# A change to a kernel

A Trainium2 kernel in raw Bass. Each change is traced through the code before it is run; then its result is given, and at the end why.

## The inputs

From the reference program:

~~~python
D_MODEL = 1024
BATCH = 1
SEQ = 512
DEPTH = 1
HG_HEADS = 4
HG_HEAD_K = 128
HG_HEAD_V = 128
HG_KEY = HG_HEADS * HG_HEAD_K
HG_VAL = HG_HEADS * HG_HEAD_V
GLA_HEADS = 4
GLA_HEAD_K = 64
GLA_HEAD_V = 128
GLA_KEY = GLA_HEADS * GLA_HEAD_K
GLA_VAL = GLA_HEADS * GLA_HEAD_V
GLA_GATE_RANK = 16
GLA_GATE_NORMALIZER = 16.0
MIX_WIDTH = HG_VAL + GLA_VAL
IN_SPLITS = (HG_KEY, HG_KEY, HG_VAL, HG_VAL, GLA_KEY, GLA_KEY, GLA_VAL, GLA_GATE_RANK, GLA_VAL)
IN_WIDTH = sum(IN_SPLITS)
CHUNK = 64
PEER_HEADS = 8
PEER_N_KEYS = 128
PEER_N_EXPERTS = PEER_N_KEYS * PEER_N_KEYS
PEER_QUERY_DIM = 256
PEER_HALF = PEER_QUERY_DIM // 2
PEER_TOPK = 16
PEER_BLOCK = 128
EPS = 1e-6
D_MIX = D_MODEL
HEAD_DIM = 64
RET_WIDTH = D_MIX // 2
SB_WIDTH = D_MIX - RET_WIDTH
N_RET_HEADS = RET_WIDTH // HEAD_DIM
N_SB_HEADS = SB_WIDTH // HEAD_DIM
RET_CHUNK = 128
SB_BLOCK = 128
ROPE_BASE = 10000.0
IN_COLS = 4 * RET_WIDTH + 3 * SB_WIDTH
N_KEYS = 128
N_EXPERTS = N_KEYS * N_KEYS
def setup_inputs(seed=0):
    out = dict(first_inputs(seed))
    for name, value in second_inputs(seed + 1).items():
        if name != "x":
            out[name + "_2"] = value
    return out
def setup_inputs(seed=0):
    import zlib
    import numpy as np
    out = dict(_drawn_inputs(seed))
    spreads = {}
    factors = {'hg_lower_logits': 3.486,
     'hg_norm_g': 2.736,
     'sb_q_gain_2': 2.977,
     'sb_k_gain_2': 3.081,
     'gla_norm_g': 3.164,
     'norm2_g': 2.691}
    for name, (base, spread) in spreads.items():
        noise = np.random.default_rng([zlib.crc32(name.encode()), seed]).standard_normal(out[name].shape)
        drawn = base * np.exp(spread * noise) if base else spread * noise
        out[name] = __import__('jax').numpy.asarray(drawn.astype(out[name].dtype))
    for name, factor in factors.items():
        out[name] = (out[name] * factor).astype(out[name].dtype)
    return out
~~~

## The kernel

This version passes the check below. Parts that the changes do not touch are left out, as marked.

~~~python
from contextlib import ExitStack
import numpy as np
import concourse.bass as bass
from concourse import mybir
F32 = mybir.dt.float32
BF16 = mybir.dt.bfloat16
U32 = mybir.dt.uint32
I32 = mybir.dt.int32
ALU = mybir.AluOpType
ACT = mybir.ActivationFunctionType
AX_X = mybir.AxisListType.X
P = 128
D = 1024
KC = D // P
SEQ = 512
NT = SEQ // P
SEC = 512
CHUNK = 64
EPS = 1e-6
NH, TOPK, NKEY = 8, 16, 128
SLOTS = NH * TOPK
GATHERED = (0, 1)
# ... lines 23 to 39 left out
EARLY_HEADS = 6
GROUPS = SLOTS // RING
IN_TILE = (64, 32, 16, 8, 4, 2, 1)
# ... lines 43 to 48 stand in the diff
def constants():
    j, i = np.meshgrid(np.arange(P), np.arange(P), indexing="ij")
    levels = [((j // s) % 2 == 0) & (i // s == j // s + 1) for s in IN_TILE] + [i == j]
    rel = np.arange(SEQ)[None, :] - np.arange(P)[:, None]
# ... lines 53 to 71 left out
    return sum(by_scalar(a, b) for a in range(QUARTERS) for b in range(BATCHES)) * layer \
# ... lines 73 to 96 left out
def unit_table():
    short = [FIRST_UNITS + (e + 1) * SHORT_UNITS // (EARLY - AHEAD) for e in range(EARLY - AHEAD)]
    done, table = 0.0, []
# ... lines 100 to 113 left out
CHUNKS = 7 * NT
# ... lines 115 to 122 left out
def bank_of(n):
    return 0 if ALONE <= n < CHUNKS else n % 2
def uses(b, n):
    return sum(bank_of(m) == b for m in range(n))
# ... lines 127 to 132 left out
        self.eng, self.sem, self.n = eng, sem, 0
# ... lines 134 to 141 left out
    def next(self, sem, by=1):
        self.n[sem.name] = self.n.get(sem.name, 0) + by
        self.eng.wait_ge(sem, self.n[sem.name])
def build(nc, a, out, mod_dram, x_dram, two_pi):
    with ExitStack() as ctx:
        def sb(name, cols, dt=F32):
            return ctx.enter_context(nc.sbuf_tensor(name, [P, cols], dt))[:, :]
        def sem(name):
            return ctx.enter_context(nc.semaphore(name))
        psum = ctx.enter_context(nc.psum_tensor("psum", [P, 8 * 512], F32))[:, :]
        ps = [psum[:, n * 512:(n + 1) * 512] for n in range(8)]
        x = sb("x", NT * D).rearrange("p (t d) -> p t d", t=NT)
        hn = sb("hn", NT * D).rearrange("p (t d) -> p t d", t=NT)
        hT_ = sb("hT", NT * D)
        hT = hT_.rearrange("p (k n) -> p k n", k=KC)
        w_ = sb("w", 2 * KC * SEC)
        wsec = [w_[:, s * KC * SEC:(s + 1) * KC * SEC].rearrange("p (k n) -> p k n", k=KC) for s in range(2)]
        big = sb("big", 64 * 256)
        wsec.append(big[:, 48 * 256:64 * 256].rearrange("p (k n) -> p k n", k=KC))
        modm = sb("mod", 6 * D)
        mod = modm.rearrange("p (r d) -> p r d", r=6)
        rows = sb("rows", 3 * D).rearrange("p (r d) -> p r d", r=3)
        tmp = sb("tmp", 12 * 256 + 128)
        srow = sb("srow", 1024)
# ... lines 166 to 171 stand in the diff
        qT = part(big, 0, 12).rearrange("p (g n) -> p g n", g=6)
        kT = part(big, 12, 12).rearrange("p (g n) -> p g n", g=6)
        cum = part(big, 24, 12).rearrange("p (g n) -> p g n", g=6)
        v1 = part(big, 36, 16).rearrange("p (m t n) -> p m t n", m=2, t=NT)
# ... lines 176 to 182 stand in the diff
        w_low = rows[:, 2, 0:KC * 16].rearrange("p (k n) -> p k n", k=KC)
        w_up = rows[0:16, 2, 256:512]
        tot = part(small, 0, 0.1875)
        offs = part(rows[:, 2, :], 2, 0.5625).rearrange("p (l g c) -> p l g c", l=3, g=6)
        among, causal = lev_[:, 0:7 * P].bitcast(I32), lev_[:, 7 * P:8 * P]
        keysT = part(big, 32, 8).rearrange("p (m n) -> p m n", m=16)
        qst = [part(big, 40 + 2 * b, 2) for b in range(2)]
        hn_, x_ = [v.rearrange("p t d -> p (t d)") for v in (hn, x)]
# ... lines 191 to 235 left out
        g_part_ = part(tmp, 5, 1.5, BF16)
        g_part = g_part_.rearrange("p (r t) -> p r t", r=3)
        gate = part(tmp, 6.5, 2)
# ... lines 239 to 244 stand in the diff
        dec = [part(big, 56 + 2 * b, 2) for b in range(2)]
        sin = part(big, 60, 0.5).rearrange("p (t n) -> p t n", t=NT)
        nsin = part(big, 60.5, 0.5).rearrange("p (t n) -> p t n", t=NT)
        cos = part(big, 61, 0.5).rearrange("p (t n) -> p t n", t=NT)
        ang = part(big, 61.5, 0.5).rearrange("p (t n) -> p t n", t=NT)
        turn = part(big, 62, 0.5).rearrange("p (t n) -> p t n", t=NT)
        rt = [part(tmp, 2 * n, 2) for n in range(2)]
        sq = part(tmp, 4, 2)
# ... lines 253 to 259 stand in the diff
        stick_sq = [part(tmp, 8 + b, 1) for b in range(2)]
        ss_sticks = small[:, 160:192]
        pos = small[:, 200:204].bitcast(I32)
# ... lines 263 to 265 left out
        ss = small[:, 0:32]
# ... lines 267 to 269 left out
        nt_ = small[:, 128:160]
        a8, g8, c8 = [[small[:, n + RING * b:n + RING * (b + 1)] for b in range(2)] for n in (160, 168, 176)]
        ccol = sb("ccol", 64)
        lb = sb("lb", 64)
        lb3 = lb[:, 0:24].rearrange("p (r h) -> p r h", r=6)
# ... lines 275 to 281 stand in the diff
        bp = [part(big, 9.5, 0.5, U32)] + [part(top_, 2 + 0.5 * (b % 2), 0.5, U32) for b in (0, 1, 0)]
        gT = part(top_, 3, 1)
# ... lines 284 to 290 stand in the diff
        def ada_bank(n):
            return ps[1] if n == ADA_LAST else ps[7]
        ones = sb("ones", P)
# ... lines 294 to 302 left out
        row_in = sem("rows_landed")
        w_landed = [sem(f"w_landed{s}") for s in range(3)]
        dec_in = [sem(f"decay_landed{s}") for s in range(2)]
# ... lines 306 to 309 left out
        pj_free = [sem(f"projection_read{b}") for b in range(2)]
        tr_done = sem("transposed")
        tr_free = [sem(f"transposed_read{b}") for b in range(2)]
        src_ready = sem("to_transpose")
        ss_done = sem("squares_ready")
        heads_summed = sem("squares_of_head_summed")
# ... lines 316 to 318 left out
        dve_to_act = sem("dve_to_act")
# ... lines 320 to 327 left out
        pv_done = sem("values_summed")
        pv_used = sem("values_read")
# ... lines 330 to 336 left out
        u_free, v_free = sem("u_slots_free"), sem("v_slots_free")
# ... lines 338 to 342 left out
        mod_in, gate_in = sem("modulation_landed"), sem("last_gate_landed")
        z_done = sem("sticks_scored")
# ... lines 345 to 347 left out
        ar_done = sem("stick_logs_summed")
        w_exp = sem("weights_raised")
        w_added = sem("own_logs_added")
# ... lines 351 to 356 stand in the diff
        picks_copied = sem("dense_picks_copied")
        x_stored, x_back, gathered_x_back = sem("x_stored"), sem("x_back"), sem("gathered_x_back")
        ub_in = [sem(f"u_block_landed{b}") for b in range(UV)]
# ... lines 360 to 375 left out
        for first in (9, 26):
            slot_of[first:first + 8] = [(2, 1 - slot_of[first - 1], slot_of[first - 1])[n % 3] for n in range(8)]
        def tr_bank(n):
            return ps[(6 if 24 <= n < 28 else 2) + n % 2]
# ... lines 380 to 389 left out
        def _(sp):
# ... lines 391 to 407 left out
            def set_x_aside(layer):
                sp.wait_ge(src_ready, 12 if layer == 0 else 40)
                for t in range(NT):
                    sp.dma_start(x_dram[t * P:(t + 1) * P, :], x[:, t, :]).then_inc(x_stored, 16)
            def expert_blocks(layer):
                for e in range(UV, EARLY + UV):
                    first_block(layer, e)
                for e in range(NKEY):
# ... lines 416 to 428 left out
                    if layer == 0 and e in MOD_BACK:
                        r = MOD_BACK[e]
                        sp.wait_ge(blk_done, NKEY)
                        sp.wait_ge(top_ready, len(GATHERED))
                        row = a["norm1_gain_2"] if r == 5 else mod_dram[0, r * D:(r + 1) * D]
                        sp.dma_start(mod[:, r, :], row.partition_broadcast(P)).then_inc(first_in, 16)
            for t in range(NT):
                sp.dma_start(x[:, t, :], a["x"][t * P:(t + 1) * P, :]).then_inc(x_in, 16)
            sp.dma_start(rows[:, 0, :], a["norm1_g"].partition_broadcast(P)).then_inc(gain_in, 16)
# ... lines 438 to 453 left out
            sp.dma_start(srow[:, 0:128], a["hg_norm_g"].partition_broadcast(P)).then_inc(cst_in, 16)
            sp.dma_start(srow[:, 128:256], a["gla_norm_g"].partition_broadcast(P)).then_inc(cst_in, 16)
# ... lines 456 to 466 left out
            sp.wait_ge(src_ready, NT)
# ... lines 468 to 476 left out
            sp.dma_start(rows[:, 1, :], a["norm2_g"].partition_broadcast(P)).then_inc(row_in, 16)
            for n in range(5, 8):
                load_section(n)
            sp.wait_ge(pv_done, 7)
            for t in range(2):
                sp.dma_start(x[:, t, :], a["x"][t * P:(t + 1) * P, :]).then_inc(x_again[0], 16)
            sp.wait_ge(pv_done, 8)
# ... lines 484 to 486 left out
            sp.wait_ge(pv_used, 8)
# ... lines 488 to 490 left out
            sp.dma_start(rows[:, 2, :], a["norm_f_g"].partition_broadcast(P)).then_inc(keys_in, 16)
# ... lines 492 to 500 left out
            sp.wait_ge(u_free, len(GATHERED) * SLOTS)
            load_section(17)
            sp.wait_ge(v_free, len(GATHERED) * SLOTS)
            load_section(18)
            sp.wait_ge(blk_summed, NKEY)
            sp.dma_start(rows[:, 1, :], a["norm2_gain_2"].partition_broadcast(P)).then_inc(row_in, 16)
            sp.dma_start(srow[:, 0:512], a["ret_norm_gain_2"].partition_broadcast(P)).then_inc(row_in, 16)
            sp.dma_start(srow[:, 512:576], a["sb_q_gain_2"].partition_broadcast(P)).then_inc(row_in, 16)
            sp.dma_start(srow[:, 576:640], a["sb_k_gain_2"].partition_broadcast(P)).then_inc(row_in, 16)
            sp.dma_start(srow[:, 640:704], a["sb_out_gain_2"].partition_broadcast(P)).then_inc(row_in, 16)
            sp.dma_start(lev_[:, 0:3 * P], a["c_sticks"]).then_inc(row_in, 16)
            sp.wait_ge(src_ready, 16)
            sp.dma_start(rows[:, 2, :], mod_dram[0, 5 * D:].partition_broadcast(P)).then_inc(gate_in, 16)
            for n in range(19, 24):
                load_section(n)
            for h in range(8):
                if h >= 2:
                    sp.wait_ge(wt_ready, NT * (h - 1))
                else:
                    sp.wait_ge(blk_ready, NKEY)
                sp.dma_start(dec[h % 2], a["c_decay"][h]).then_inc(dec_in[h % 2], 16)
                if h == 1:
# ... lines 523 to 530 stand in the diff
            load_section(28)
            set_x_aside(1)
            for e in range(UV):
# ... lines 534 to 541 left out
            for n, t in enumerate(DENSE):
                for c in range(2):
                    cs = slice(c * SEC, (c + 1) * SEC)
                    sp.wait_ge(out_ready, len(GATHERED) + 2 * n + c + 1)
                    sp.dma_start(out[t * P:(t + 1) * P, cs], x[:, t, cs]).then_inc(out_done, 16)
            sp.wait_ge(out_done, 16 * (len(GATHERED) + 2 * len(DENSE)))
        @block.tensor
        def _(pe):
            seen = Seen(pe)
            n_out, n_tr, n_sec = [0], [0], [0]
            def next_bank():
# ... lines 553 to 555 left out
                if uses(b, n):
                    pe.wait_ge(pj_free[b], uses(b, n))
# ... lines 558 to 570 left out
            def transpose4(blocks):
                n = n_tr[0]
                n_tr[0] += 1
                if n >= 2:
                    pe.wait_ge(tr_free[n % 2], n // 2)
                for b, s in enumerate(blocks):
                    last = nc.tensor.transpose(tr_bank(n)[:, b * P:(b + 1) * P], s, ident)
                last.then_inc(tr_done, 1)
            def transposes_read():
                for b in range(2):
                    pe.wait_ge(tr_free[b], (n_tr[0] + 1 - b) // 2)
# ... lines 582 to 589 left out
            def mixed_to_queries():
                base = n_tr[0] // 2
# ... lines 592 to 602 left out
                def turned_so_far(tiles):
                    for b in range(2):
                        pe.wait_ge(tr_free[b], base + tiles)
# ... lines 606 to 786 left out
            def values(h, st, v_of, width, first=False, bank=ps[0]):
                if not first:
                    seen.next(pv_used)
                for t in range(NT):
                    for j in range(t + 1):
                        last = nc.tensor.matmul(bank[:, t * width:(t + 1) * width], st[:, j, t * P:(t + 1) * P], v_of(j),
                                                start=j == 0, stop=j == t)
                last.then_inc(pv_done, 1)
# ... lines 795 to 801 left out
            full, heads = slice(0, P), [slice(0, 64), slice(64, P)]
            of_group = [(g, full) for g in range(4)] + [(4 + n // 2, heads[n % 2]) for n in range(4)]
            pe.wait_ge(pj_free[1], uses(1, ALONE))
# ... lines 805 to 872 left out
            project_and_turn(behind_first=turn_one)
            project_and_turn(behind_first=turn_one)
            project_tokens(behind_first=turn_one)
# ... lines 876 to 909 stand in the diff
                    if m >= 2:
# ... lines 911 to 920 stand in the diff
                        sums = key_sums[h % 2][:, 0, :] if j == 1 else key_sums[h % 2][:, 1:3, :]
                        last = nc.tensor.matmul(bank[:, 2 * P:SEQ - j * P], sticks[:, 1, :], sums, start=False, stop=True)
# ... lines 923 to 928 stand in the diff
            queries(1)
            first_experts(1)
            dense_experts(1)
        @block.scalar
        def _(act):
            seen, step, steps, root_step = Seen(act), Chain(act, c_act), Chain(act, c_spread), Chain(act, c_root)
            n_out, n_tr = [0], [0]
# ... lines 936 to 942 left out
            def turned(dst):
                n = n_tr[0]
                n_tr[0] += 1
                act.wait_ge(tr_done, n + 1)
                nc.scalar.activation(dst, tr_bank(n).rearrange("p (c n) -> p c n", c=4), ACT.Copy).then_inc(tr_free[n % 2], 1)
            def turned_keys(t):
                n = n_tr[0]
                n_tr[0] += 1
                act.wait_ge(tr_done, n + 1)
                bank = tr_bank(n).rearrange("p (c n) -> p c n", c=4)
                nc.scalar.activation(skT[0:64, :, t * P:(t + 1) * P], bank[0:64], ACT.Copy)
                nc.scalar.activation(sk_odd[64:P, :, t * P:(t + 1) * P], bank[64:P], ACT.Copy).then_inc(tr_free[n % 2], 1)
# ... lines 955 to 964 left out
            def squares(t):
                nc.scalar.activation(hn[:, t, :], x[:, t, :], ACT.Square, accum_out=ss[:, t:t + 1]).then_inc(ss_done, 1)
            def head_out(h, width, at, done, square=None, summed=0, of=ps[0]):
                act.wait_ge(pv_done, done)
                bank = of[:, 0:NT * width].rearrange("p (t n) -> p t n", t=NT)
                last = nc.scalar.activation(hn[:, :, at + h * width:at + (h + 1) * width], bank, ACT.Copy)
                if square is not None:
                    if summed:
                        act.wait_ge(heads_summed, summed)
                    last = nc.scalar.activation(square.rearrange("p (t n) -> p t n", t=NT), bank, ACT.Square)
                last.then_inc(pv_used, 1)
# ... lines 976 to 986 left out
            def take(i):
# ... lines 988 to 995 left out
                elif s == 3:
                    dst = qT[:, 4 + c, :] if c < 2 else kT[:, 2 + c, :]
# ... lines 998 to 1005 left out
            def modulation(n):
# ... lines 1007 to 1011 left out
                nc.scalar.activation(mod_row, ada_bank(n)[0:1, :], ACT.Copy).then_inc(ada_copied, 1)
# ... lines 1013 to 1028 left out
            for i in range(ALONE + 2):
                take(i)
                if i == 1:
                    seen.next(low_done)
                    nc.scalar.activation(glow, ps[4][0:16, :], ACT.Copy).then_inc(low_copied, 1)
# ... lines 1034 to 1048 left out
            for h in range(8):
                act.wait_ge(far_done, h + 1)
                if h >= 2:
                    act.wait_ge(pv_done, h - 1)
                st = near[h % 2]
                nc.scalar.activation(st[:, 0:2, 256:512], ps[2].rearrange("p (j n) -> p j n", j=2), ACT.Copy)
                nc.scalar.activation(st[:, 0, P:2 * P], ps[3][:, 0:P], ACT.Copy)
                nc.scalar.activation(st[:, 2, 3 * P:4 * P], ps[3][:, P:2 * P], ACT.Copy).then_inc(far_copied, 1)
                if h == 0:
                    modulation(ADA_LAST)
                g = {0: 1, 1: 2, 2: 3, 3: 4, 5: 5}.get(h, 0)
                if h == 6:
# ... lines 1061 to 1066 stand in the diff
                    take(i)
                if g:
                    exponentials(g, 2)
                if h >= 1:
                    head_out(h - 1, P, 0, h, wide_sq, h - 1, ps[1])
# ... lines 1072 to 1076 left out
            def mixed_to_queries(layer):
                def tile_squares(t, outputs=2):
                    skip(outputs)
                    for b in range(2):
                        act.wait_ge(pj_free[b], uses(b, n_out[0]))
# ... lines 1082 to 1098 left out
            act.wait_ge(pv_used, 8)
            mixed_to_queries(0)
            def queries(layer):
                for m in range(33):
                    if m < 32:
# ... lines 1104 to 1106 left out
                        nc.scalar.activation(qst[m % 2][:, 0:2 * P], bank[:, 0:2 * P], ACT.Copy).then_inc(free, 1)
# ... lines 1108 to 1123 left out
            def copy_picks(layer, n):
# ... lines 1125 to 1128 left out
                nc.scalar.activation(gT[:, cols], ps[6 + n][:, 2 * P:3 * P], ACT.Copy).then_inc(picks_copied, 1)
            def block_gelu(layer, e):
# ... lines 1131 to 1134 left out
                nc.scalar.activation(zg(e), ps[4 + e % 2][:, 0:ND], ACT.Gelu).then_inc(blk_gelu, 1)
# ... lines 1136 to 1146 left out
            def copy_gates(layer, q, m):
# ... lines 1148 to 1150 left out
                nc.scalar.activation(gates[q % 2][:, :, 2 * m:2 * m + 2, :],
                                     ps[6 + m % 2].rearrange("p (j i a) -> p a j i", a=QA, i=8), ACT.Copy).then_inc(ga_copied, 1)
# ... lines 1153 to 1217 left out
            def tile_out(dst, t):
                bank, free = projected()
                nc.scalar.activation(dst[:, t, :], bank, ACT.Copy).then_inc(free, 1)
# ... lines 1221 to 1250 left out
            def turned_queries(t):
                turned(sqT[:, :, t * P:(t + 1) * P])
            for turned_heads in (turned_queries, turned_keys):
                for t in range(NT):
                    bank, free = projected()
                    nc.scalar.activation(sq, bank, ACT.Square).then_inc(ss_done, 1)
                    root(8)
# ... lines 1258 to 1299 stand in the diff
            dense_acts(1)
        @block.vector
        def _(dve):
            seen, step, chosen = Seen(dve), Chain(dve, c_dve), Chain(dve, c_top)
            picks, spreads = Chain(dve, c_picks), Chain(dve, c_first)
            n_out = [0]
            tt, ts, stt = nc.vector.tensor_tensor, nc.vector.tensor_scalar, nc.vector.scalar_tensor_tensor
            def spread(v, shape):
                while len(v.shape) < len(shape):
                    v = v.unsqueeze(len(v.shape))
                return v.to_broadcast(shape)
# ... lines 1311 to 1318 left out
            def rstd(n, count, at=0, sums=ss):
                c = slice(at, at + n)
                ts(var[:, c], sums[:, c], 1.0 / count, EPS, ALU.mult, ALU.add).then_inc(var_ready, 1)
# ... lines 1322 to 1327 left out
            def normed_tile(t, gain, shift=None):
# ... lines 1329 to 1332 left out
                last.then_inc(src_ready, 1)
# ... lines 1334 to 1338 left out
            nc.vector.memset(ones, 1.0).then_inc(dve_to_act, 1)
            for t in (2, 3):
                dve.wait_ge(x_in, 16 * NT)
                nc.vector.tensor_tensor_reduce(out=hn[:, t, :], in0=x[:, t, :], in1=x[:, t, :], scale=1.0, scalar=0.0,
                                               op0=ALU.mult, op1=ALU.add, accum_out=ss[:, t:t + 1]).then_inc(ss_done, 1)
# ... lines 1344 to 1350 left out
            tt(lb3[:, 1, :], lb3[:, 1, :], lb3[:, 2, :], ALU.subtract).then_inc(dve_to_act, 1)
# ... lines 1352 to 1373 left out
            def forget(c):
                n = NT + c
                dve.wait_ge(pj_free[n % 2], uses(n % 2, n + 1))
                step(ts(cum[:, c, :], kT[:, c, :], lb3[:, 5, c:c + 1], lb3[:, 4, c:c + 1], ALU.mult, ALU.add))
                ts(kT[:, c, :], cum[:, c, :], -1.0, 1.0, ALU.mult, ALU.add).then_inc(dve_to_act, 1)
# ... lines 1379 to 1484 left out
            def by_head(v, n, width):
                return v.rearrange("p (h n) -> p h n", n=width), [P, n, width]
# ... lines 1487 to 1786 left out
            def add_rows(layer, g):
# ... lines 1788 to 1794 left out
                for b in range(RING):
# ... lines 1796 to 1802 left out
                    last.then_inc(v_free, 1)
                    dve.wait_ge(v_free, n + 1)
# ... lines 1805 to 1826 left out
            def rotated(t):
                nonlocal n_rt
                bank, free, count = projected()
                if n_rt >= 2:
                    dve.wait_ge(tr_done, 32 + n_rt - 1)
                if n_rt:
                    dve.wait_ge(src_ready, 4 * NT + n_rt)
# ... lines 1834 to 1841 left out
                tt(r, r, t3, ALU.add).then_inc(src_ready, 1)
            skip(2 * NT)
            dve.wait_ge(row_in, 16 * 7)
            step(ts(srow[:, 512:576], srow[:, 512:576], 64 ** -0.5, None, ALU.mult))
            step(nc.vector.tensor_copy(ident16, ident))
            ts(later_keys, sticks[:, 2, :], 2.0 ** 100, -2.0 ** 100, ALU.mult, ALU.add).then_inc(later_ready, 1)
            for m in range(2):
                for t in range(NT):
# ... lines 1850 to 1853 left out
                    if n_rt >= 2:
                        dve.wait_ge(tr_done, 32 + n_rt - 1)
                    dve.wait_ge(src_ready, 4 * NT + n_rt)
                    r = rt[n_rt % 2]
                    n_rt += 1
                    r3, shape = by_head(r, 8, 64)
                    tt(r3, by_head(bank, 8, 64)[0], spread(rs[:, 0:8], shape), ALU.mult).then_inc(free, 1)
                    dve.wait_ge(free, count)
                    g = srow[:, 512 + 64 * m:576 + 64 * m].unsqueeze(1).to_broadcast(shape)
                    tt(r3, r3, g, ALU.mult).then_inc(src_ready, 1)
            for m in range(2):
# ... lines 1865 to 1910 stand in the diff
                    wd = SEQ - j * P
# ... lines 1912 to 1919 stand in the diff
                        stick_squares(m // NT - 2)
                if n < STICKS:
                    h, j = n // NT, NT - 1 - n % NT
                    wd = SEQ - j * P
                    dve.wait_ge(ln_ready, n + 1)
                    if j == NT - 1:
# ... lines 1926 to 1939 stand in the diff
                step(tt(sh, sh, spread(rs[:, 8 * t:8 * t + 8], sshape), ALU.mult))
                tt(sh, sh, srow[:, 640:704].unsqueeze(1).to_broadcast(sshape), ALU.mult).then_inc(src_ready, 1)
            for t, s in OUT_ORDER:
                bank, free, count = projected()
                cs = slice(s * SEC, (s + 1) * SEC)
                step(tt(t3, bank, mod[:, 2, cs], ALU.mult))
# ... lines 1946 to 1953 left out
        def _(pool):
# ... lines 1955 to 1965 left out
            for layer in range(2):
                for n in range(4 * GROUPS):
                    kind, g = unit(n)
                    t, at = g // GROUPS, layer * 2 * GROUPS + g
                    if kind == "u":
                        pool.wait_ge(top_ready, layer * len(GATHERED) + t + 1)
                        fetch(layer_u[layer], ur, u_in, u_free, at, t, g % GROUPS)
# ... lines 1973 to 1993 stand in the diff
           "w_out_2", "peer_w_query_2", "peer_down_2", "peer_up_2"]
def kernel(**inputs):
# ... lines 1996 to 2017 left out
~~~

## The check

Each version is built for the chip and then run in the instruction-level simulator with its race detector on. The run must end, and the outputs must be finite and agree with the reference within bounds. A version can fail by a data race, a semaphore race, a deadlock, NaN or inf, wrong values, a read of memory that it has not written, or a refusal by the build. The simulator fills memory that was never written with NaN and refuses most reads of bytes that still belong to an earlier tile.

## Change 1, to the kernel above

~~~diff
--- before.py
+++ after.py
@@ -43,6 +43,7 @@
 NLEV = len(IN_TILE) + 1
 LOOK = 2
 STICKS = 8 * NT
+AHEAD_HEADS = 3
 NEG = -3.0e38
 TWO_PI = 6.283185307179586
 ROUND = 12582912.0
@@ -166,6 +167,7 @@
         lev_ = sb("levels", NLEV * P)
         ident = sb("ident", P)
         small = sb("small", 256)
+        top_ = sb("chosen", 1024)
         def part(base, at_kib, kib, dt=F32):
             v = base[:, int(at_kib * 256):int((at_kib + kib) * 256)]
             return v if dt == F32 else v.bitcast(dt)
@@ -176,7 +178,6 @@
         sg1 = modm[:, 0:4096].rearrange("p (m t n) -> p m t n", m=2, t=NT)
         NQK = len(IN_TILE) + 2
         qk = [part(big, 52 + 2 * n, 2) for n in range(6)] + [modm[:, 4096 + 512 * n:4608 + 512 * n] for n in range(3)]
-        st1 = [hT_[:, b * 2048:(b + 1) * 2048].rearrange("p (j n) -> p j n", j=NT) for b in range(2)]
         ex = [part(tmp, 2 * n, 2) for n in range(3)]
         reset = part(tmp, 10, 2)
         glow = srow[0:16, 512:1024]
@@ -239,6 +240,7 @@
         y = ysum = part(tmp, 8.5, 4)
         rqT, rkT, sqT, skT = [part(big, 8 * n, 8).rearrange("p (g n) -> p g n", g=4) for n in range(4)]
         sk_odd = part(modm, 0, 8).rearrange("p (g n) -> p g n", g=4)
+        rk_odd = [v.rearrange("p (g n) -> p g n", g=2) for v in (rows[:, 0, :], part(modm, 20, 4))]
         rv = part(big, 32, 8).rearrange("p (t n) -> p t n", t=NT)
         sv = part(big, 40, 8).rearrange("p (t n) -> p t n", t=NT)
         rg = part(big, 48, 8).rearrange("p (t n) -> p t n", t=NT)
@@ -253,7 +255,12 @@
         t3 = part(tmp, 6, 2)
         ab = [part(tmp, 2 * n, 2) for n in range(LOOK + 2)]
         z_bank = [ps[1], ps[4], ps[5]]
-        stay = [part(big, 8 * n, 8).rearrange("p (j n) -> p j n", j=NT) for n in range(2)]
+        def triangle(base, at):
+            widths = [SEQ - j * P for j in range(NT)]
+            return [base[:, at + sum(widths[:j]):at + sum(widths[:j + 1])] for j in range(NT)]
+        stay = [triangle(w_, 1280 * n) for n in range(2)]
+        weights = [triangle(hT_, 1280 * n) for n in range(2)]
+        ret = [triangle(hT_, 2560), [top_[:, 0:512], top_[:, 512:896], w_[:, 3328:3584], w_[:, 3584:3712]]]
         wide_sq = part(tmp, 10, 2)
         near = [x_[:, b * 2048:(b + 1) * 2048].rearrange("p (j n) -> p j n", j=NT) for b in range(2)]
         ada_w = [v.rearrange("p (k n) -> p k n", k=2) for v in (x[:, 0, :], x[:, 1, :], x[:, 2, :], rows[:, 0, :], rows[:, 1, :])]
@@ -275,7 +282,6 @@
         bg = lb[:, 32:34]
         keyno = sb("key_numbers", P)
         keyno16 = sb("key_numbers_16", P // 2).bitcast(BF16)
-        top_ = sb("chosen", 1024)
         ia = [part(top_, 0, 0.5), part(big, 46, 0.5)]
         ib = [part(top_, 0.5, 0.5), part(big, 46.5, 0.5)]
         bv = [part(big, 9, 0.5)] + [part(top_, 1 + 0.5 * (b % 2), 0.5) for b in (0, 1, 0)]
@@ -284,7 +290,7 @@
         y_dense = [psum[:, n * D:(n + 1) * D] for n in range(len(DENSE))]
         sticks = lev_[:, 0:3 * P].rearrange("p (m n) -> p m n", m=3)
         later_keys, ident16 = [lev_[:, 3 * P + n * P // 2:3 * P + (n + 1) * P // 2].bitcast(BF16) for n in range(2)]
-        key_sums = [part(rows[:, 0, :], 2 * n, 1.5).rearrange("p (m n) -> p m n", m=3) for n in range(2)]
+        key_sums = [part(w_, 10 + 1.5 * n, 1.5).rearrange("p (m n) -> p m n", m=3) for n in range(2)]
         ada_b = [part(tmp, 6 + 2 * b, 2) for b in range(2)]
         ada_sum = [part(top_, 2 * b, 2) for b in range(2)] + [x[:, 3, b * SEC:(b + 1) * SEC] for b in range(2)]
         mod_row = srow[0:1, 512:1024]
@@ -351,6 +357,8 @@
         wt_ready = sem("weights_ready")
         later_ready = sem("later_keys_ready")
         others_zeroed = sem("rows_of_other_head_zeroed")
+        ret_scored, ret_done, ret_used = sem("retention_scored"), sem("retention_values_summed"), sem("retention_values_read")
+        ret_summed, rg_ready = sem("squares_of_retention_summed"), sem("gate_times_gain_ready")
         keys_added = sem("stays_of_later_tiles_added")
         picks_ready = sem("dense_picks_ready")
         picks_turned = sem("dense_picks_turned")
@@ -523,8 +531,9 @@
                     sp.wait_ge(pj_done, outputs_through(22) + 1)
                     sp.dma_start(modm[:, 2 * D:5 * D], mod_dram[0, 2 * D:5 * D].partition_broadcast(P)).then_inc(mod_in, 16)
             load_section(24)
+            sp.wait_ge(ar_done, STICKS)
             load_section(25)
-            sp.wait_ge(pv_used, 8 + 16)
+            sp.wait_ge(pv_used, 8 + 8)
             load_section(26)
             sp.dma_start(keysT, layer_keys[1].rearrange("d (m n) -> d m n", m=16)).then_inc(keys_in, 16)
             load_section(27)
@@ -876,34 +885,49 @@
             transposes_read()
             for b in range(2):
                 pe.wait_ge(pj_free[b], uses(b, n_out[0]))
-            for h in range(8):
-                prt = heads[h % 2]
+            def head_values(bank, st, v_of, done):
+                for t in range(NT):
+                    for j in range(t + 1):
+                        last = nc.tensor.matmul(bank[:, t * 64:(t + 1) * 64], st[j][:, (t - j) * P:(t - j + 1) * P], v_of(j),
+                                                start=j == 0, stop=j == t)
+                last.then_inc(done, 1)
+            def ret_score(h, j):
+                n = h * NT + j
+                if n >= 2:
+                    pe.wait_ge(wt_ready, n - 1)
+                keys = rk_odd[h // 4][:, h // 2 % 2, :] if h % 2 else rkT[:, h // 2, :]
+                nc.tensor.matmul(ps[2 + n % 2][:, 0:SEQ - j * P], keys[:, j * P:(j + 1) * P], rqT[:, h // 2, j * P:SEQ],
+                                 start=True, stop=True).then_inc(ret_scored, 1)
+            def ret_values(h):
+                pe.wait_ge(wt_ready, (h + 1) * NT)
+                if h:
+                    pe.wait_ge(ret_used, h)
+                head_values(ps[0][:, 256:512], ret[h % 2], lambda j: rv[:, j, h * 64:(h + 1) * 64], ret_done)
+            pe.wait_ge(others_zeroed, 3)
+            for h in range(AHEAD_HEADS):
                 for j in range(NT):
-                    n = h * NT + j
-                    if n >= 4:
-                        pe.wait_ge(wt_ready, n - 3)
-                    nc.tensor.matmul(ps[4 + n % 4][:, 0:SEQ - j * P], rkT[prt, h // 2, j * P:(j + 1) * P],
-                                     rqT[prt, h // 2, j * P:SEQ], start=True, stop=True).then_inc(z_done, 1)
-                if h >= 1:
-                    pe.wait_ge(wt_ready, h * NT)
-                    values(h - 1, st1[(h - 1) % 2], lambda j: rv[:, j, (h - 1) * 64:h * 64], 64, first=h == 1)
-            pe.wait_ge(wt_ready, 8 * NT)
-            values(7, st1[1], lambda j: rv[:, j, 448:512], 64)
+                    ret_score(h, j)
+                if h:
+                    ret_values(h - 1)
             pe.wait_ge(later_ready, 1)
-            pe.wait_ge(others_zeroed, 2)
+            pe.wait_ge(others_zeroed, 5)
             def score(h, j, bank):
                 nc.tensor.matmul(bank[:, 0:SEQ - j * P], (skT, sk_odd)[h % 2][:, h // 2, j * P:(j + 1) * P],
                                  sqT[:, h // 2, j * P:SEQ], start=True, stop=False)
                 return nc.tensor.matmul(bank[:, 0:P], ident16, later_keys, start=False, stop=True)
             def stick_values(h):
                 pe.wait_ge(w_exp, NT * (h + 1))
-                values(8 + h, st1[h % 2], lambda i: sv[:, i, h * 64:(h + 1) * 64], 64, False)
+                if h:
+                    seen.next(pv_used)
+                head_values(ps[0][:, 0:256], weights[h % 2], lambda i: sv[:, i, h * 64:(h + 1) * 64], pv_done)
             for n in range(STICKS + LOOK):
                 if n < STICKS:
                     h, j = n // NT, NT - 1 - n % NT
                     if n > LOOK:
                         pe.wait_ge(z_used, n - LOOK)
                     score(h, j, z_bank[n % (LOOK + 1)]).then_inc(z_done, 1)
+                if AHEAD_HEADS * NT + n < 8 * NT:
+                    ret_score(AHEAD_HEADS + n // NT, n % NT)
                 m = n - LOOK
                 if m >= 0:
                     h, j = m // NT, NT - 1 - m % NT
@@ -911,10 +935,9 @@
                         pe.wait_ge(w_added, m - 1)
                     bank = ps[6 + m % 2]
                     pe.wait_ge(sp_ready, m + 1)
-                    last = nc.tensor.matmul(bank[:, 0:SEQ - j * P], sticks[:, 0, :], stay[h % 2][:, j, j * P:SEQ],
-                                            start=True, stop=j == NT - 1)
+                    last = nc.tensor.matmul(bank[:, 0:SEQ - j * P], sticks[:, 0, :], stay[h % 2][j], start=True, stop=j == NT - 1)
                     if j < NT - 1:
-                        last = nc.tensor.matmul(bank[:, P:2 * P], sticks[:, 1, :], stay[h % 2][:, j + 1, (j + 1) * P:(j + 2) * P],
+                        last = nc.tensor.matmul(bank[:, P:2 * P], sticks[:, 1, :], stay[h % 2][j + 1][:, 0:P],
                                                 start=False, stop=j == NT - 2)
                     if j < NT - 2:
                         pe.wait_ge(keys_added, 2 * h + NT - 2 - j)
@@ -923,6 +946,8 @@
                     last.then_inc(ar_done, 1)
                     if h and j == NT - 2:
                         stick_values(h - 1)
+                if n % NT == 1 and AHEAD_HEADS - 1 + n // NT < 8:
+                    ret_values(AHEAD_HEADS - 1 + n // NT)
             stick_values(7)
             seen.next(pv_used)
             mixed_to_queries()
@@ -1061,6 +1086,7 @@
                     act.wait_ge(pj_free[0], uses(0, 6 * NT))
                     for c in range(NT):
                         nc.scalar.activation(sg1[:, 0, c, :], sg1[:, 0, c, :], ACT.Silu)
+                    nc.scalar.preload_act_table_set("natural_log_exp_and_others")
                 if g:
                     exponentials(g, 5)
                 for i in chunks_of_head(h)[:1]:
@@ -1258,42 +1284,58 @@
                     if t:
                         turned_heads(t - 1)
                 turned_heads(3)
-            for dst in (rqT, rkT):
-                for t in range(NT):
-                    turned(dst[:, :, t * P:(t + 1) * P])
+            for t in range(NT):
+                turned(rqT[:, :, t * P:(t + 1) * P])
+            for t in range(NT):
+                n = n_tr[0]
+                n_tr[0] += 1
+                act.wait_ge(tr_done, n + 1)
+                bank = tr_bank(n).rearrange("p (c n) -> p c n", c=4)
+                nc.scalar.activation(rkT[0:64, :, t * P:(t + 1) * P], bank[0:64], ACT.Copy)
+                nc.scalar.activation(rk_odd[0][64:P, :, t * P:(t + 1) * P], bank[64:P, 0:2], ACT.Copy)
+                nc.scalar.activation(rk_odd[1][64:P, :, t * P:(t + 1) * P], bank[64:P, 2:4], ACT.Copy).then_inc(tr_free[n % 2], 1)
             skip(2 * NT)
             for t in range(NT):
                 bank, free = projected()
                 nc.scalar.activation(rg[:, t, :], bank, ACT.Silu).then_inc(free, 1)
-            for h in range(8):
-                head_out(h, 64, 0, 8 + h + 1)
             nc.scalar.preload_act_table_set("natural_log_exp_and_others")
+            def ret_out(h):
+                act.wait_ge(ret_done, h + 1)
+                nc.scalar.activation(hn[:, :, h * 64:(h + 1) * 64], ps[0][:, 256:512].rearrange("p (t n) -> p t n", t=NT), ACT.Copy)\
+                    .then_inc(ret_used, 1)
+            for h in range(AHEAD_HEADS - 1):
+                ret_out(h)
             for n in range(STICKS + LOOK):
                 if n < STICKS:
                     wd = SEQ - (NT - 1 - n % NT) * P
                     z, l = z_bank[n % (LOOK + 1)][:, 0:wd], ab[n % (LOOK + 2)][:, 0:wd]
-                    act.wait_ge(z_done, STICKS + n + 1)
+                    act.wait_ge(z_done, n + 1)
                     if n >= LOOK + 2:
                         act.wait_ge(w_added, n - LOOK - 1)
                     step(nc.scalar.activation(l, z, ACT.Abs))
                     step(nc.scalar.activation(l, l, ACT.Exp, scale=-1.0))
                     nc.scalar.activation(l, l, ACT.Ln, bias=1.0).then_inc(ln_ready, 1)
-                if n in (2, 5, 8, 11):
+                if n in (1, 8, 16, 24):
+                    p = n // 8
                     seen.next(dve_to_act)
-                    act.wait_ge(heads_summed, 8 + n // 3)
-                    nc.scalar.activation(wide_sq, hn[:, n // 3, 0:512], ACT.Square).then_inc(ss_done, 1)
-                if n == 14:
+                    if p:
+                        act.wait_ge(ret_summed, p)
+                    nc.scalar.activation(wide_sq.rearrange("p (t n) -> p t n", t=NT), hn[:, :, p * P:(p + 1) * P], ACT.Square)\
+                        .then_inc(ss_done, 1)
+                if n == 26:
                     root(8 * NT)
                 m = n - LOOK
                 if m >= 0:
                     h, j = m // NT, NT - 1 - m % NT
                     act.wait_ge(w_added, m + 1)
-                    w = st1[h % 2][:, j, j * P:SEQ]
+                    w = weights[h % 2][j]
                     nc.scalar.activation(w, w, ACT.Exp).then_inc(w_exp, 1)
                     if j == 0 and h >= 1:
-                        head_out(h - 1, 64, 512, 8 + 8 + h, stick_sq[(h - 1) % 2], 8 + 4 + h - 2 if h >= 3 else 0)
-            head_out(7, 64, 512, 8 + 8 + 8, stick_sq[1], 8 + 4 + 6)
-            act.wait_ge(pv_used, 8 + 16)
+                        head_out(h - 1, 64, 512, 8 + h, stick_sq[(h - 1) % 2], 8 + h - 2 if h >= 3 else 0)
+                if n % NT == 2 and AHEAD_HEADS - 1 + n // NT < 8:
+                    ret_out(AHEAD_HEADS - 1 + n // NT)
+            head_out(7, 64, 512, 8 + 8, stick_sq[1], 8 + 6)
+            act.wait_ge(pv_used, 8 + 8)
             mixed_to_queries(1)
             queries(1)
             first_acts(1)
@@ -1865,46 +1907,50 @@
                 for t in range(NT):
                     rotated(t)
             skip(NT)
-            for h in range(8):
-                if h == 3:
-                    dve.wait_ge(mod_in, 16)
-                    step(stt(rows[:, 1, :], mod[:, 4, :], 1.0, rows[:, 1, :], ALU.add, ALU.mult))
-                dve.wait_ge(dec_in[h % 2], 16 * (h // 2 + 1))
-                if h >= 2:
-                    dve.wait_ge(pv_done, 8 + h - 1)
+            def ret_weights(h, j):
+                n = h * NT + j
+                if j == 0:
+                    dve.wait_ge(dec_in[h % 2], 16 * (h // 2 + 1))
+                    if h >= 2:
+                        dve.wait_ge(ret_done, h - 1)
+                dve.wait_ge(ret_scored, n + 1)
+                wd = SEQ - j * P
+                tt(ret[h % 2][j], ps[2 + n % 2][:, 0:wd], dec[h % 2][:, 0:wd], ALU.mult).then_inc(wt_ready, 1)
+            for h in range(AHEAD_HEADS):
                 for j in range(NT):
-                    n = h * NT + j
-                    dve.wait_ge(z_done, n + 1)
-                    wd = SEQ - j * P
-                    tt(st1[h % 2][:, j, j * P:SEQ], ps[4 + n % 4][:, 0:wd], dec[h % 2][:, 0:wd], ALU.mult).then_inc(wt_ready, 1)
-            def centred(t):
-                rv_, rshape = by_head(hn[:, t, 0:512], 8, 64)
-                mean = nt_[:, 0:8]
-                step(nc.vector.tensor_reduce(mean, rv_, AX_X, ALU.add))
-                step(ts(mean, mean, 1.0 / 64, None, ALU.mult))
-                tt(rv_, rv_, spread(mean, rshape), ALU.subtract).then_inc(dve_to_act, 1)
-                step(tt(rg[:, t, :], rg[:, t, :], srow[:, 0:512], ALU.mult))
+                    ret_weights(h, j)
+            def centred(p):
+                pair = hn[:, :, p * P:(p + 1) * P].rearrange("p t (h n) -> p t h n", n=64)
+                mean = nt_[:, 0:8].rearrange("p (t h) -> p t h", h=2)
+                dve.wait_ge(ret_used, 2 * p + 2)
+                step(nc.vector.tensor_reduce(mean, pair, AX_X, ALU.add))
+                step(ts(nt_[:, 0:8], nt_[:, 0:8], 1.0 / 64, None, ALU.mult))
+                tt(pair, pair, mean.unsqueeze(3).to_broadcast([P, NT, 2, 64]), ALU.subtract).then_inc(dve_to_act, 1)
             def gated(t):
                 rv_, rshape = by_head(hn[:, t, 0:512], 8, 64)
                 step(tt(rv_, rv_, spread(rs[:, 8 * t:8 * t + 8], rshape), ALU.mult))
+                dve.wait_ge(rg_ready, t + 1)
                 step(tt(hn[:, t, 0:512], hn[:, t, 0:512], rg[:, t, :], ALU.mult))
             def stick_squares(h):
-                dve.wait_ge(pv_used, 8 + 8 + h + 1)
+                dve.wait_ge(pv_used, 8 + h + 1)
                 nc.vector.tensor_reduce(ss_sticks.rearrange("p (t h) -> p t h", t=NT)[:, :, h],
                                         stick_sq[h % 2].rearrange("p (t n) -> p t n", t=NT), AX_X, ALU.add).then_inc(heads_summed, 1)
             for n in range(STICKS + LOOK + 1):
-                if n in (1, 4, 7, 10):
-                    dve.wait_ge(pv_used, 8 + 8)
-                    centred(n // 3)
-                if n in (3, 6, 9, 12):
+                if n in (1, 7, 15, 23):
+                    centred((n + 1) // 8)
+                if n in (2, 9, 17, 25):
+                    p = n // 8
                     seen.next(ss_done)
-                    t = n // 3 - 1
-                    nc.vector.tensor_reduce(ss[:, 8 * t:8 * t + 8], by_head(wide_sq, 8, 64)[0], AX_X, ALU.add).then_inc(heads_summed, 1)
-                if n == 15:
-                    dve.wait_ge(heads_summed, 8 + NT)
+                    nc.vector.tensor_reduce(ss.rearrange("p (t h) -> p t h", t=NT)[:, :, 2 * p:2 * p + 2],
+                                            wide_sq.rearrange("p (t h n) -> p t h n", t=NT, n=64), AX_X, ALU.add).then_inc(ret_summed, 1)
+                if n == 13:
+                    dve.wait_ge(mod_in, 16)
+                    step(stt(rows[:, 1, :], mod[:, 4, :], 1.0, rows[:, 1, :], ALU.add, ALU.mult))
+                if n == 27:
+                    dve.wait_ge(ret_summed, 4)
                     rstd(8 * NT, 64)
-                if n in (16, 18, 20, 22):
-                    gated(n // 2 - 8)
+                if n in (28, 29, 30, 31):
+                    gated(n - 28)
                 m = n - LOOK
                 if 0 <= m < STICKS:
                     h, j = m // NT, NT - 1 - m % NT
@@ -1912,8 +1958,8 @@
                     dve.wait_ge(ar_done, m + 1)
                     dve.wait_ge(z_used, m + 1)
                     if j == NT - 1:
-                        dve.wait_ge(pv_done, 8 + 8 + h - 1)
-                    tt(st1[h % 2][:, j, j * P:SEQ], ps[6 + m % 2][:, 0:wd], ab[m % (LOOK + 2)][:, 0:wd], ALU.add).then_inc(w_added, 1)
+                        dve.wait_ge(pv_done, 8 + h - 1)
+                    tt(weights[h % 2][j], ps[6 + m % 2][:, 0:wd], ab[m % (LOOK + 2)][:, 0:wd], ALU.add).then_inc(w_added, 1)
                 m = n - LOOK - 1
                 if m >= 0:
                     if m % NT == 1 and m // NT >= 2:
@@ -1926,14 +1972,16 @@
                         if h >= 2:
                             dve.wait_ge(ar_done, NT * (h - 1))
                         else:
-                            dve.wait_ge(z_done, STICKS + 1)
-                    sv_ = stay[h % 2][:, j, j * P:SEQ]
+                            dve.wait_ge(z_done, 1)
+                    sv_ = stay[h % 2][j]
                     z, l = z_bank[n % (LOOK + 1)][:, 0:wd], ab[n % (LOOK + 2)][:, 0:wd]
                     stt(sv_, z, 0.0, l, ALU.max, ALU.add).then_inc(sp_ready, 1)
                     stt(l, z, 0.0, l, ALU.min, ALU.subtract).then_inc(z_used, 1)
+                if AHEAD_HEADS * NT + n < 8 * NT:
+                    ret_weights(AHEAD_HEADS + n // NT, n % NT)
             stick_squares(6)
             stick_squares(7)
-            dve.wait_ge(heads_summed, 8 + NT + 8)
+            dve.wait_ge(heads_summed, 8 + 8)
             rstd(8 * NT, 64, 0, ss_sticks)
             for t in TURNS:
                 sh, sshape = by_head(hn[:, t, 512:1024], 8, 64)
@@ -1973,21 +2021,31 @@
                     else:
                         fetch(layer_v[layer], vr, v_in, v_free, at, t, g % GROUPS)
                 if layer == 0:
+                    pool.wait_ge(v_free, len(GATHERED) * SLOTS)
+                    nc.gpsimd.memset(rkT[64:P], 0.0).then_inc(others_zeroed, 1)
                     pool.wait_ge(blk_summed, NKEY)
+                    nc.gpsimd.memset(rk_odd[0][0:64], 0.0).then_inc(others_zeroed, 1)
+                    pool.wait_ge(src_ready, 16)
+                    nc.gpsimd.memset(rk_odd[1][0:64], 0.0).then_inc(others_zeroed, 1)
                     nc.gpsimd.memset(skT[64:P], 0.0).then_inc(others_zeroed, 1)
-                    pool.wait_ge(src_ready, 16)
                     nc.gpsimd.memset(sk_odd[0:64], 0.0).then_inc(others_zeroed, 1)
                     add = nc.gpsimd.tensor_tensor
+                    pool.wait_ge(others_zeroed, 5)
+                    pool.wait_ge(row_in, 16 * 7)
+                    for t in range(NT):
+                        n = CHUNKS + 8 + 32 + 6 * NT + t
+                        pool.wait_ge(pj_free[bank_of(n)], uses(bank_of(n), n + 1))
+                        add(rg[:, t, :], rg[:, t, :], srow[:, 0:512], ALU.mult).then_inc(rg_ready, 1)
                     for h in range(8):
                         s, k = stay[h % 2], key_sums[h % 2]
                         if h >= 2:
                             pool.wait_ge(ar_done, NT * (h - 1))
                         pool.wait_ge(sp_ready, NT * h + 2)
-                        add(k[:, 0, :], s[:, 3, 3 * P:SEQ], s[:, 2, 3 * P:SEQ], ALU.add).then_inc(keys_added, 1)
+                        add(k[:, 0, :], s[3], s[2][:, P:2 * P], ALU.add).then_inc(keys_added, 1)
                         pool.wait_ge(keys_added, 2 * h + 1)
                         pool.wait_ge(sp_ready, NT * h + 3)
-                        add(k[:, 1, :], s[:, 2, 2 * P:3 * P], s[:, 1, 2 * P:3 * P], ALU.add)
-                        add(k[:, 2, :], k[:, 0, :], s[:, 1, 3 * P:SEQ], ALU.add).then_inc(keys_added, 1)
+                        add(k[:, 1, :], s[2][:, 0:P], s[1][:, P:2 * P], ALU.add)
+                        add(k[:, 2, :], k[:, 0, :], s[1][:, 2 * P:3 * P], ALU.add).then_inc(keys_added, 1)
 _INPUTS = ["x", "norm1_g", "w_in", "hg_lower_logits", "hg_norm_g", "gla_w_gate_up", "gla_b_gate", "gla_norm_g", "w_out",
            "norm2_g", "peer_w_q", "peer_u", "peer_v", "norm_f_g", "c_2", "positions_2", "ada_w_2", "ada_b_2",
            "norm1_gain_2", "norm2_gain_2", "w_in_2", "ret_norm_gain_2", "sb_q_gain_2", "sb_k_gain_2", "sb_out_gain_2",
~~~

### Trace

1. Hunks in order.
- `AHEAD_HEADS = 3`.
- `top_` is allocated earlier, at the same size.
- `st1` is removed.
- `rk_odd` lies over `rows[:, 0, :]` and `modm` 20 to 24 KiB.
- `stay`, `weights` and `ret` become triangles in `w_`, `hT_` and `top_`.
- `key_sums` moves to `w_`.
- Five new semaphores.
- SP: waits `ar_done` 32 before section 25, and `pv_used` 16.
- PE: retention scores go to `ps[2 + n % 2]`, retention values to `ps[0][:, 256:512]`, stick values to `ps[0][:, 0:256]`, interleaved.
- ACT: an extra table preload, split key copies, `ret_out`, squares per head pair, new counts.
- DVE: `ret_weights`, `centred(p)`, new trigger points and counts.
- Pool: five memsets, the `rg` product, triangle indices.

2. Layout. The widths 512, 384, 256 and 128 sum to 1280. In `w_`, `stay` takes columns 0 to 2560, `key_sums` 2560 to 3328 and the tail of `ret[1]` 3328 to 3712. These are disjoint and all inside `wsec[0]` (0 to 4096). In `hT_`, `weights` takes 0 to 2560 and `ret[0]` 2560 to 3840 of 4096. `top_` gives 896 of 1024. No allocation grows.

3. Weight slots. The first DVE writes into these triangles wait on `ret_scored` or `z_done`, which PE raises after its last projection. The Trainium skill, "TensorE: Matmul & The Clock Gate", states that matmuls start and end in program order, so the old contents have been read. The last reader of `ret[1]` is `ret_values(7)` at n = 21, before `ar_done` reaches 32, which guards section 25. The slot of section 24 is set in lines left out.

4. Odd keys. `rk_odd[h // 4][:, h // 2 % 2, :]` gives [0][0], [0][1], [1][0], [1][1] for h = 1, 3, 5, 7. These are chunks 0 to 3 of `bank[64:P]` as ACT copies them. Pool zeroes the other 64 partitions of `rkT` and `rk_odd` in its first three memsets, and `pe.wait_ge(others_zeroed, 3)` covers them; 5 covers `skT` and `sk_odd`. `rk_odd[1]` overlays `mod[:, 5]`, the norm gain, and its memset follows `src_ready` 16. All Pool operands are in SBUF.

5. Score banks. `transposes_read()` frees `ps[2]` and `ps[3]` first. Score n waits `wt_ready >= n - 1`, so DVE has read score n − 2 from the same bank. `ret_weights(h, 0)` waits `ret_done >= h - 1`, the read of `ret[h % 2]` by head h − 2.

6. Cycles in the retention chain? PE trip n scores index 12 + n and needs `wt_ready` 11 + n, raised at the end of DVE trip n − 1. That trip needs `ln_ready` n and `ar_done` n − 2, both available from trips up to n − 1. `ret_values(3)` at n = 5 needs `wt_ready` 16 (DVE trip 3) and `ret_used` 3 (ACT trip 2). `centred` at 1, 7, 15, 23 needs `ret_used` 2, 4, 6, 8, given by the prologue and ACT trips 6, 14, 22.

7. `root` at ACT trip 26 pairs with `rstd` at DVE trip 27; its body is left out. To reach trip 27, DVE trip 26 needs `ln_ready` 27 (issued before `root`), `ar_done` 25 and `pv_done` 13 (PE trip 23). No printed wait depends on ACT passing `root`, so no cycle shows.

8. Counts. ACT waits `pv_used` 8 after the heads of layer 0. `stick_values(1..7)` plus the final `seen.next(pv_used)` add 8, giving 16, as SP and ACT expect. `head_out(h - 1, ..., 8 + h - 2)` reuses the square buffer of head h − 3, whose sum is increment 8 + h − 2. `heads_summed` ends at 16. The output index 92 + t in the Pool wait depends on lines left out.

9. Bank `ps[0]`. It is 512 fp32 columns, one bank, and both halves use all 128 partitions. The Trainium skill, "PSUM — Partial Sum Buffer", states that two engines on the same bank and quadrant collide even at disjoint columns, and that guards must go by bank. Before the change every use of `ps[0]` here went through one chain, `pv_done` then `pv_used`. Now there are two chains: `ret_done`/`ret_used` and `pv_done`/`pv_used`.

10. Schedule on that bank:
- PE `ret_values` at n = 1, 5, 9, …, 21.
- ACT `ret_out` at the end of n = 2, 6, …, 22.
- PE `stick_values(h - 1)` at j = 2, m = 4h + 1, so n = 7, 11, ….
- ACT `head_out(h - 1)` at j = 0, m = 4h + 3, so n = 9, 13, ….

11. Is `stick_values(0)` at PE trip 7 ordered with `ret_out(3)` at ACT trip 6? PE's waits up to that point, and the latest ACT work each implies:
- `z_used` 5: DVE trip 4, hence ACT's Ln of trip 4.
- `wt_ready` 18: DVE trip 5, hence Ln of trip 5.
- `w_added` 4 and `sp_ready` 6: DVE trip 5.
- `keys_added` is not awaited at j = 2.
- `w_exp` 4: ACT trip 5.
- With h = 0 there is no `pv_used` wait, and the last `ret_used` wait was for 3.

None reaches the end of ACT trip 6. Conversely `ret_out(3)` waits only `ret_done` 4 (PE trip 5), with `z_done` 7 and `w_added` 5 (PE trip 6) before it. PE's write of `ps[0][:, 0:256]` and ACT's read of `ps[0][:, 256:512]` are unordered.

12. The mirror case at n = 9. `ret_values(4)` waits `wt_ready` 20 (DVE trip 7) and `ret_used` 4 (ACT trip 6), then writes columns 256 to 512. `head_out(0)` reads columns 0 to 256 after `pv_done` 9 and `w_added` 8. `w_added` 8 follows `ar_done` 8, which PE raises just before it starts `ret_values(4)`. The 10 fp32 matmuls therefore begin as DVE adds and ACT runs its Exp and then the two reads, so the overlap is likely in time too. Both patterns repeat every four trips up to n = 23.

13. Accumulation bits. Each group in `head_values` ends before the next `start=True` clears the bank's bits, and clearing leaves the data, so sharing the bank does not spoil the sums themselves.

14. Remaining places. `mean` in `nt_` is rewritten only after DVE has seen `ss_done`, which follows `dve_to_act` from the subtraction that read it. `wide_sq` is guarded by `ret_summed >= p`. `gated(t)` waits `rg_ready`. The Pool slices `s[2][:, P:2 * P]`, `s[1][:, P:2 * P]` and `s[1][:, 2 * P:3 * P]` are query columns 384, 256 and 384 onward, as before. The `rows[:, 1, :]` update follows `mod_in`.

15. Weighing. Layout, counts and liveness close on printed lines; the slot of section 24 and the index 92 + t rest on lines left out. The missing order on `ps[0]` holds on every schedule and is first met between PE trip 7 and ACT trip 6. The forecast is a data race in the form of a PSUM bank conflict. A pass would need the detector to judge by bytes alone, since the two halves do not overlap.

Verdict before the run: it fails with a data race (chance of passing: 20 in 100).

### Result

The version failed with a data race.

~~~text
PsumBankConflict: PSUM bank conflict (core 0): Activation READ(psum) and the earlier PE WRITE(psum) both use PSUM bank 0, partitions 0-31, and nothing orders them: the earlier instruction is PE instruction #6122 and engine Activation is only synchronized with PE instructions through #6111.
Prior Instruction I-8817 :  PE Matmult out=[dt.float32@psum_set+128:[[4096, 128], [1, 64]]] in=[dt.float32@big_set+11264:[[16384, 128], [1, 64]], dt.float32@hT_set+896:[[4096, 128], [1, 128]]] start_tensor_calc=False stop_tensor_calc=True tile_size=(128, 128) tile_position=(0, 0) 
Current Instruction I-18371 : ACT Activation wait:S[retention_values_summed]>=4 out=[dt.float32@hn_set+192:[[4096, 128], [1024, 4], [1, 64]]] in=[dt.float32@psum_set+256:[[4096, 128], [1, 256]], 0, 1, 0] func=ActivationFunctionType.Copy  update:S[retention_values_read]++1
~~~

## Trying a fix

Step 11 found this. Matmult I-8817 writes `psum_set+128` from `hT_set+896`, tile 2 of `stick_values(0)`; Activation I-18371, waiting `retention_values_summed` 4, is `ret_out(3)`. Bank 0 needs one chain: moving retention values to `ps[3]`, with scores only in `ps[2]`, also closes step 12.

~~~diff
--- before.py
+++ after.py
@@ -894,8 +894,8 @@
             def ret_score(h, j):
                 n = h * NT + j
-                if n >= 2:
-                    pe.wait_ge(wt_ready, n - 1)
+                if n:
+                    pe.wait_ge(wt_ready, n)
                 keys = rk_odd[h // 4][:, h // 2 % 2, :] if h % 2 else rkT[:, h // 2, :]
-                nc.tensor.matmul(ps[2 + n % 2][:, 0:SEQ - j * P], keys[:, j * P:(j + 1) * P], rqT[:, h // 2, j * P:SEQ],
+                nc.tensor.matmul(ps[2][:, 0:SEQ - j * P], keys[:, j * P:(j + 1) * P], rqT[:, h // 2, j * P:SEQ],
                                  start=True, stop=True).then_inc(ret_scored, 1)
             def ret_values(h):
@@ -903,5 +903,5 @@
                 if h:
                     pe.wait_ge(ret_used, h)
-                head_values(ps[0][:, 256:512], ret[h % 2], lambda j: rv[:, j, h * 64:(h + 1) * 64], ret_done)
+                head_values(ps[3][:, 0:256], ret[h % 2], lambda j: rv[:, j, h * 64:(h + 1) * 64], ret_done)
             pe.wait_ge(others_zeroed, 3)
             for h in range(AHEAD_HEADS):
@@ -1302,5 +1302,5 @@
             def ret_out(h):
                 act.wait_ge(ret_done, h + 1)
-                nc.scalar.activation(hn[:, :, h * 64:(h + 1) * 64], ps[0][:, 256:512].rearrange("p (t n) -> p t n", t=NT), ACT.Copy)\
+                nc.scalar.activation(hn[:, :, h * 64:(h + 1) * 64], ps[3][:, 0:256].rearrange("p (t n) -> p t n", t=NT), ACT.Copy)\
                     .then_inc(ret_used, 1)
             for h in range(AHEAD_HEADS - 1):
@@ -1916,5 +1916,5 @@
                 dve.wait_ge(ret_scored, n + 1)
                 wd = SEQ - j * P
-                tt(ret[h % 2][j], ps[2 + n % 2][:, 0:wd], dec[h % 2][:, 0:wd], ALU.mult).then_inc(wt_ready, 1)
+                tt(ret[h % 2][j], ps[2][:, 0:wd], dec[h % 2][:, 0:wd], ALU.mult).then_inc(wt_ready, 1)
             for h in range(AHEAD_HEADS):
                 for j in range(NT):
~~~

Each bank now has one chain: scores `ret_scored`/`wt_ready`, retention values `ret_done`/`ret_used`, stick values `pv_done`/`pv_used`. The tighter score wait is the new risk. PE trip n needs `wt_ready` 12 + n, raised in DVE trip n - 1, which needs only `ln_ready` n, `ar_done` n - 2 and scores of earlier PE trips, so no cycle appears. Faults after trip 6, in section 24's slot or `root`, could still be hidden. Chance of passing: 83 in 100.

The patched version passed the check.

The pass confirms that retention and stick values no longer meet on one bank; it was not run on a chip. The patch cures both pairs, and gives up score double-buffering: score n waits for the read of n − 1. "Bank 0 needs one chain" is too strong, since cross waits would serve. "needs only" is false: DVE trip 7 also waits `ret_used` 4, trip 2 `ss_done`; both come from earlier trips.

## Why change 1 failed

The rule stands in the message and in the Trainium skill, "PSUM — Partial Sum Buffer": two engines on one bank and quadrant collide even at disjoint columns. Before the change one `pv_done`/`pv_used` chain ordered all these uses of `ps[0]`. On a chip an overlap in time raises `PSUM_COLLISION` and gives wrong reads.

The trace in hindsight. The forecast was right. Steps 9 to 11 decided it. Step 6 is off by one trip: DVE trip k raises `wt_ready` to 13 + k, so the count 11 + n comes at the end of DVE trip n − 2, not n − 1, as step 11 has it (18 at trip 5 for PE trip 7). The conclusion of step 6, no cycle, stands. The second fault of step 12 was not reported by the run; the patched version closes it too, because the two kinds of values no longer share a bank. The result settles the doubt of step 15: for two engines in PSUM the detector judges by bank and quadrant, not bytes. Steps 3 (slot of section 24), 7 (body of `root`) and 8 (index 92 + t) rested on left-out lines; the patched version leaves them unchanged and passes in the simulator.

To carry over. When a change splits one PSUM bank by columns between two producer and reader chains, list every PE, ACT or DVE access of that bank by loop trip. Any two accesses from different engines to the same quadrant of it, two reads included, need an order one way or the other, across the chains too. Otherwise the chains need separate banks or quadrants.
